# A change to a kernel

A Trainium2 kernel in raw Bass. Each change is traced through the code before it is run; then its result is given, and at the end why.

## The inputs

From the reference program:

~~~python
D_MODEL = 2048
BATCH = 1
SEQ = 256
DEPTH = 1
PLE_DIM = 256
EPS = 1e-6
GM_CHUNK = 128
GM_GROUP_DIM = 128
GM_GROUPS = D_MODEL // 256
GM_WIDTH = GM_GROUPS * GM_GROUP_DIM
DN_HEAD_DIM = 128
DN_HEADS = D_MODEL // DN_HEAD_DIM
DN_WIDTH = DN_HEADS * DN_HEAD_DIM
DN_CONV = 4
DN_CHUNK = 64
D_FF = ((-(-(8 * D_MODEL) // 3) + 255) // 256) * 256
IN_SIZES = (2 * GM_WIDTH, 3 * DN_WIDTH, DN_WIDTH, DN_HEADS, DN_HEADS, 2 * D_MODEL)
IN_WIDTH = sum(IN_SIZES)
IN_SPLIT_POINTS = tuple(int(c) for c in np.cumsum(IN_SIZES)[:-1])
kernel_name = "hybrid_gmlp_gated_deltanet_block"
~~~

The reference program's inputs, by name, type and shape:

~~~text
x: float32 [1, 256, 2048]
p: float32 [1, 1, 256, 256]
norm_mix: float32 [1, 2048]
w_in: float32 [1, 2048, 14368]
gm_v_norm: float32 [1, 1024]
gm_w_s: float32 [1, 8, 128, 128]
gm_b_s: float32 [1, 8, 128]
dn_conv_w: float32 [1, 4, 6144]
dn_a_log: float32 [1, 16]
dn_dt_bias: float32 [1, 16]
dn_out_norm: float32 [1, 128]
w_branch_a: float32 [1, 1024, 2048]
w_branch_b: float32 [1, 2048, 2048]
w_out: float32 [1, 2048, 2048]
norm_ffn: float32 [1, 2048]
w_gate_up: float32 [1, 2048, 11264]
w_down: float32 [1, 5632, 2048]
ple_norm: float32 [1, 2048]
w_ple_gate: float32 [1, 2048, 2048]
w_ple_proj: float32 [1, 256, 2048]
norm_final: float32 [2048]
~~~

## The kernel

This version passes the check below. Parts that the changes do not touch are left out, as marked.

~~~python
import itertools
import numpy as np
import concourse.bass as bass
from concourse import mybir
F32 = mybir.dt.float32
F32R = mybir.dt.float32r
ACT = mybir.ActivationFunctionType
ALU = mybir.AluOpType
ds = bass.ds
P = 128
SEQ = 256
D = 2048
TILES = SEQ // P
KD = D // P
HEADS = 16
GROUP = 4
NGROUPS = HEADS // GROUP
# ... lines 18 to 23 left out
WIDE = 512
HALF_K = 4
WIDE_K = 2
RING = 4
LEAD = 3
EPS = 1e-6
# ... lines 30 to 44 left out
MB = D // WIDE
PLAN = [("v", 1, 2 * HWIDE, (1, 1)), ("qkvz", NGROUPS, GH, (4, 4)), ("u", 1, 4 * HID, (2, 2)),
# ... lines 47 to 57 left out
for _name, _n, _low in (("qkvz", 8 * NGROUPS, 7 * NGROUPS), ("u", 4, 4), ("ffn", 2 * FB, 2 * FB)):
# ... lines 59 to 65 left out
def build(nc, win, wba, wa, wb, wo, wgu, wd, wpg, wpp, xT_d, xk_d, pT_d, cols_d, hv_d, gmw_d, gmb_d, fin_d, out_d):
# ... lines 67 to 70 left out
    def at(name, shape, dt, offset=None):
        size = int(np.prod(shape[1:])) * 4
        if offset is None:
            offset = cursor[0]
            cursor[0] += (size + 31) // 32 * 32
        return nc.alloc_sbuf_tensor_at(name, shape, dt, offset=offset)
    def sem(name):
        return nc.alloc_semaphore(name)
    raw = at("raw", [P, RING, HALF_K, COLS], F32)
    whi = at("whi", [P, RING, HALF_K, COLS], F32R)
    wlo = at("wlo", [P, RING, HALF_K, COLS], F32R)
    xT = at("xT", [P, KD, SEQ], F32)
    ax = at("ax", [P, KD, 2, SEQ], F32R)
    ahi, alo = ax[:, :, 0], ax[:, :, 1]
    region = cursor[0]
    cursor[0] += 2 * KF * SEQ * 4
    def shared(name, shape, dt, kib):
        return at(name, shape, dt, offset=region + int(kib * 1024))
    oT = shared("oT", [P, HEADS, SEQ], F32, 0)
    conv = [shared(f"conv_{c}", [P, GROUP, SEQ], F32, 16 + 4 * n) for n, c in enumerate("qkv")]
    vbeta = shared("vbeta", [P, 8, P], F32, 36)
    kend = shared("kend", [P, GROUP, P], F32, 34)
    ktail = shared("ktail", [P, GROUP, P], F32, 42)
    qdec = shared("qdec", [P, GROUP, P], F32, 44)
    negm = shared("negm", [P, 8, P], F32, 46)
    qkT = shared("qkT", [P, 8, P], F32, 50)
    inv = shared("inv", [P, 8, P], F32, 54)
    invT = shared("invT", [P, 8, P], F32, 58)
    blk_m = shared("blk_m", [P, 32, 32], F32, 62)
    blk_x = shared("blk_x", [P, 32, 8], F32, 66)
    blk_eye = shared("blk_eye", [P, 32, 8], F32, 67)
    blk_t = shared("blk_t", [P, 32, 8], F32, 68)
    blk_xT = shared("blk_xT", [P, 8, 32], F32, 69)
    diagT = shared("diagT", [P, 8, 32], F32, 70)
    diag = shared("diag", [P, 8, 32], F32, 73)
# ... lines 106 to 112 stand in the diff
    zt = xT[:].rearrange("p k n -> p (k n)")[:, TILES * GM:TILES * (GM + WIDE)].rearrange("p (m n) -> p m n", m=TILES)
    uT = shared("uT", [P, GMT, SEQ], F32, 28)
    gb = shared("gb", [P, GROUP, SEQ], F32, 28)
    gmw = shared("gmw", [P, GMT, P], F32, 24)
    gmb = shared("gmb", [P, GMT, P], F32, 36)
    ytmp = shared("ytmp", [P, GMT, SEQ], F32, 16)
    wba_sb = shared("wba_sb", [P, KD, 48], F32, 62)
    wsp = shared("wsp", [P, KD, 112], F32R, 74)
    g1 = shared("g1", [48, SEQ], F32, 71)
    g2 = shared("g2", [48, SEQ], F32, 72)
    mask_m = shared("mask_m", [P, P], F32, 85)
    mask_q = shared("mask_q", [P, P], F32, 85.5)
    bg = shared("bg", [80, SEQ], F32, 86)
    ident = shared("ident", [P, P], F32, 87)
    ya = shared("ya", [P, GMT, 2, SEQ], F32R, 72)
    yahi, yalo = ya[:, :, 0], ya[:, :, 1]
    yb = shared("yb", [P, KD, 2, SEQ], F32R, 40)
    ybhi, yblo = yb[:, :, 0], yb[:, :, 1]
    mx = shared("mx", [P, KD, 2, SEQ], F32R, 0)
    mhi, mlo = mx[:, :, 0], mx[:, :, 1]
    fx = shared("fx", [P, KF, 2, SEQ], F32R, 0)
    fhi, flo = fx[:, :, 0], fx[:, :, 1]
    pw = shared("pw", [P, TILES, D], F32, 0)
    gfin = shared("gfin", [P, D], F32, 32)
    cols = at("cols", [P, NCOL], F32)
    eye = cols[:, C_CONV:C_CONV + P]
    ones = at("ones", [P, P], F32)
    R = at("R", [P, SEQ], F32)
    Rt = at("Rt", [P, SEQ], F32)
    hv = at("hv", [48, 3], F32)
# ... lines 143 to 148 stand in the diff
    xpart = at("xpart", [P, TILES], F32)
    xmean = at("xmean", [P, TILES], F32)
    xroot = at("xroot", [P, TILES], F32)
    preload = at("preload", [P, 3], F32)
    vsum = at("vsum", [P, 2, TILES], F32)
    vrms = at("vrms", [P, TILES], F32)
    sqsum = at("sqsum", [P, 2, SEQ], F32)
    t = [at(f"t{n}", [P, GROUP, SEQ], F32) for n in range(3)]
    praw = t[1][:, 0:PLE // P]
    sig = [t[n][:].rearrange("p (m a) n -> p m (a n)", m=TILES) for n in (0, 2)]
    squares = t[1][:].rearrange("p (m a) n -> p m (a n)", m=TILES)
    mixed = squares
    pre_at = cursor[0]
    pre = at("pre", [P, GROUP, SEQ + 4], F32)
    px = at("px", [P, PLE // P, 2, SEQ], F32R, offset=pre_at)
    phi, plo = px[:, :, 0], px[:, :, 1]
    acc = [nc.alloc_psum_tensor(f"acc{n}", [P, 2, WIDE], F32) for n in range(2)]
    ps = [nc.alloc_psum_tensor(f"ps{n}", [P, 2, WIDE], F32) for n in range(2)]
    psf = [x[:].rearrange("p a n -> p (a n)") for x in ps]
    def heads(flat, width):
        return flat.rearrange("p (h n) -> p h n", n=width)
    accv = [a[:].rearrange("p m (q n) -> p m q n", q=2) for a in acc]
    spare = [x[:].rearrange("p m (q n) -> p m q n", q=2) for x in ps]
    psv = [heads(x, SEQ) for x in psf]
    psq = [heads(x, P) for x in psf]
# ... lines 174 to 190 left out
    q_meaned, k_turned, k_summed, k_rooted, v_weighed, k_kept = (sem("q_meaned"), sem("k_turned"), sem("k_summed"), sem("k_rooted"),
# ... lines 192 to 194 left out
    vT_out, k_scaled, v_scaled = sem("vT_out"), sem("k_scaled"), sem("v_scaled")
    m_stored, m_in, x_inv, x_stored, invT_placed, inv_zero = (sem("m_stored"), sem("m_in"), sem("x_inv"), sem("x_stored"),
                                                           sem("invT_placed"), sem("inv_zero"))
    exp_done, q_folded, q_summed = sem("exp_done"), sem("q_folded"), sem("q_summed")
# ... lines 199 to 201 left out
    o_mean, o_root, o_turned, ps_free = sem("o_mean"), sem("o_root"), sem("o_turned"), sem("ps_free")
# ... lines 203 to 211 left out
    p_in, p_hi, p_lo, pw_done = sem("p_in"), sem("p_hi"), sem("p_lo"), sem("pw_done")
# ... lines 213 to 217 left out
    UNITS = ((0, WIDE), (WIDE, WIDE), (2 * WIDE, WIDE), (3 * WIDE, COLS), (3 * WIDE + COLS, COLS))
    OUT_DVE, OUT_ACT, OUT_POOL, OUT_LAST = slice(0, 704), slice(704, 1536), slice(1536, 1792), slice(1792, D)
# ... lines 220 to 247 left out
    def use_half(pe, phase, i, n, buf, first, last, h, x, rows=False, into=acc, low_first=False):
        s = n % RING
        if rows:
# ... lines 251 to 257 left out
            for kt in range(WIDE_K):
                for m in range(TILES):
                    mm = nc.tensor.matmul(into[buf][:, m], x[:, WIDE_K * h + kt, 0, m * P:(m + 1) * P], wlo_w[:, s, kt],
                                          start=False, stop=last and kt == WIDE_K - 1, skip_group_check=True)
        else:
            def high(begin, end):
                pe.wait_ge(hi_done, half_of(phase, i, n) + 1)
                for kt in range(HALF_K):
                    for m in range(2):
                        mm = times_high(acc[buf][:, m], s, kt, m, x, HALF_K * h + kt, begin and kt == 0, end and kt == HALF_K - 1)
                return mm
            def low(begin, end):
                pe.wait_ge(lo_done, half_of(phase, i, n) + 1)
                for kt in range(HALF_K):
                    for m in range(2):
                        mm = times_low(acc[buf][:, m], s, kt, m, x, HALF_K * h + kt, begin and kt == 0, end and kt == HALF_K - 1)
                return mm
            if low_first:
                low(first, False)
                mm = high(False, last)
            else:
                high(first, False)
                mm = low(False, last)
        mm.then_inc(half_used, 1)
    def use_pair(pe, phase, i, n, buf, first, last, h, x, low_first):
        def high(begin, end):
            for p in range(2):
                pe.wait_ge(hi_done, half_of(phase, i, n + p) + 1)
                for kt in range(HALF_K):
                    for m in range(2):
                        mm = times_high(acc[buf][:, m], (n + p) % RING, kt, m, x, HALF_K * (h + p) + kt,
                                        begin and p == 0 and kt == 0, end and p == 1 and kt == HALF_K - 1)
                if low_first:
                    mm.then_inc(half_used, 1)
        def low(begin, end):
            for p in range(2):
                pe.wait_ge(lo_done, half_of(phase, i, n + p) + 1)
                for kt in range(HALF_K):
                    for m in range(2):
                        mm = times_low(acc[buf][:, m], (n + p) % RING, kt, m, x, HALF_K * (h + p) + kt,
                                       begin and p == 0 and kt == 0, end and p == 1 and kt == HALF_K - 1)
                if not low_first:
                    mm.then_inc(half_used, 1)
# ... lines 301 to 323 left out
    def carry_wait(eng):
        eng.sem_inc(waits_carried, 1)
# ... lines 326 to 333 left out
    X_PARTS = (slice(0, 2), slice(2, 4), slice(4, 8), slice(8, 12), slice(12, 16))
    with nc.Block() as block:
        @block.sync
        def _(sp):
# ... lines 338 to 348 left out
            with sp.Fori(0, NGROUPS) as g:
# ... lines 350 to 376 left out
            for m in range(TILES):
# ... lines 378 to 381 left out
                last = slice(OUT_POOL.start, OUT_LAST.stop)
# ... lines 383 to 385 left out
        def _(pool):
# ... lines 387 to 411 left out
            for q in range(8):
                pool.wait_ge(x0_sq, q + 1)
                g.tensor_tensor(sqsum[:], sqsum[:], piece(t[1], q % 2), ALU.add).then_inc(sq_added, 1)
                pool.wait_ge(sq_added, q + 1)
            INV_STEPS = 63
            def invert(d, v):
                chain(g.tensor_copy(blk_x[:], blk_eye[:]), v + 1)
                pool.wait_ge(m_in, 64 * (d + 1))
                for j in range(31):
# ... lines 421 to 424 left out
                    chain(g.tensor_tensor(blk_x[:, j + 1:32, 0:c], blk_x[:, j + 1:32, 0:c], tmp, ALU.add), v + 3 + 2 * j)
                carry_wait(pool)
                g.tensor_copy(blk_xT[:], blk_x[:].rearrange("p i c -> p c i")).then_inc(x_inv, 1)
                pool.wait_ge(diagT_in, 16 * (d + 1))
                carry_wait(pool)
                for a in range(4):
                    g.tensor_copy(invT[32 * a:32 * a + 32, :, 32 * a:32 * a + 32], diagT[32 * a:32 * a + 32]).then_inc(invT_placed, 1)
                    pool.wait_ge(invT_placed, 4 * d + a + 1)
                    carry_wait(pool)
# ... lines 434 to 436 left out
            def keep_k(n):
                pool.wait_ge(conv_silu, n)
                carry_wait(pool)
                g.tensor_copy(kend[:], conv[1][:, :, P:SEQ]).then_inc(k_kept, 1)
            keep_k(1)
            v0 = 4
            with pool.Fori(0, NGROUPS - 1) as d:
                invert(d, v0 + d * INV_STEPS)
                pool.wait_ge(exp_done, d + 1)
                pool.wait_ge(diff_done, 2 * d + 2)
                load_rows(pool, d + 1, g_in)
                pool.wait_ge(delta_out, 5 * d + 3)
                keep_k(2 * d + 3)
                square_o(d)
            v0 += (NGROUPS - 1) * INV_STEPS
            invert(NGROUPS - 1, v0)
            v0 += INV_STEPS
            pool.wait_ge(conv_done, 12 * NGROUPS)
            chain(g.memset(eye, 0.0), v0 + 1)
            g.affine_select(out=eye, in_=eye, compare_op=ALU.not_equal, fill=1.0, base=0,
                            pattern=[[-1, P]], channel_multiplier=1).then_inc(eye_again, 1)
# ... lines 458 to 463 stand in the diff
            pool.dma_start(gmb[:].rearrange("p g n -> p (g n)"), gmb_d.to_broadcast([P, GM])).then_inc(gm_bias_in, 16)
            pool.wait_ge(gm_in, 16)
            g.affine_select(out=gmw[:], in_=gmw[:], compare_op=ALU.is_ge, fill=0.0, base=0,
                            pattern=[[0, GMT], [1, P]], channel_multiplier=-1).then_inc(gm_masked, 1)
            pool.wait_ge(sv_out, 1)
            pool.dma_start(xtok, xk_d).then_inc(x_again, 16)
            def residual(n):
                s = res[n]
                pool.wait_ge(sq_summed, n + 1)
                g.memset(sqsum[:], 0.0).then_inc(s["added"], 1)
                pool.wait_ge(s["added"], 1)
                for q in range(MB):
                    pool.wait_ge(s["sq"], q + 1)
                    for a in range(2):
                        g.tensor_tensor(sqsum[:], sqsum[:], piece(t[1], a), ALU.add).then_inc(s["added"], 1)
                        pool.wait_ge(s["added"], 2 * q + a + 2)
            residual(0)
            with pool.Fori(0, FB // 2) as i:
                for j in range(2):
                    pool.wait_ge(ff_silu, 2 * i + j + 1)
                    g.tensor_tensor(piece(t[1], j), piece(t[0], j), over(R[:], 2), ALU.mult).then_inc(ff_gate, 1)
# ... lines 485 to 499 left out
        def _(pe):
            mm = nc.tensor.matmul
# ... lines 502 to 513 left out
            def sum_squares(n):
                for k in range(2):
                    last = mm(psf[0][:, 0:SEQ], ones[:], sqsum[:, k], start=(k == 0), stop=(k == 1))
                last.then_inc(sq_summed, 1)
            def beta_a():
                pe.wait_ge(inv_zero, 1)
                pe.wait_ge(wba_split, 2)
                for k in range(KD):
                    last = mm(ps[1][0:112, 0], wsp[:, k], ax[:, k].rearrange("p q n -> p (q n)"), start=(k == 0), stop=(k == KD - 1))
                last.then_inc(ba_out, 1)
            def r_columns():
                pe.wait_ge(r_done, 1)
                for m in range(TILES):
                    last = mm(psf[0][:, WIDE + m:WIDE + m + 1], R[0:1, m * P:(m + 1) * P], ones[0:1, 0:1], start=True, stop=True)
                last.then_inc(rcol_out, 1)
            def tok_columns(g):
# ... lines 530 to 532 left out
                for m in range(TILES):
                    last = nc.tensor.transpose(psf[1][:, m * 80:m * 80 + 80], bg[:, m * P:(m + 1) * P], ident[0:80, 0:80])
                last.then_inc(tok_T, 1)
            def first_sum():
                pe.wait_ge(sq_added, 8)
                sum_squares(0)
            pe.wait_ge(consts_made, 1)
            for n in range(WARM):
                mm(ps[1][:, n % 2], ones[:], over(ones[:], 4), start=True, stop=True)
            pe.wait_ge(consts_made, 6)
            def x_part(c):
                return lambda: pe.wait_ge(x0_lo, c + 1)
            x_part(0)()
            def tok_tile(ap, h, m):
                return ap[:, h, m * P:(m + 1) * P]
            def turn_k(g):
                pe.wait_ge(conv_silu, 2 * g + 1)
                for m in range(TILES):
                    for h in range(GROUP):
                        last = nc.tensor.transpose(psq[0][:, 4 * m + h], tok_tile(conv[1], h, m), ident[:])
                last.then_inc(k_turned, 1)
# ... lines 554 to 563 stand in the diff
                    pe.wait_ge(ps_free, 1)
                else:
                    pe.wait_ge(delta_act, 3 * g)
                pe.wait_ge(conv_silu, 2 * g + 1)
                for m in range(TILES):
                    for h in range(GROUP):
                        last = mm(psq[1][:, 4 * m + h], tok_tile(conv[1], h, m), tok_tile(conv[1], h, m), start=True, stop=True)
                last.then_inc(gram_m_out, 1)
            def gram_q(g):
                pe.wait_ge(conv_silu, 2 * g + 2)
                pe.wait_ge(negm_done, g + 1)
                for m in range(TILES):
                    for h in range(GROUP):
                        last = mm(psq[1][:, 4 * m + h], tok_tile(conv[1], h, m), tok_tile(conv[0], h, m), start=True, stop=True)
                last.then_inc(gram_q_out, 1)
            def transpose_v(d):
                pe.wait_ge(convv_silu, d + 1)
                pe.wait_ge(qkT_done, d + 1)
                for m in range(TILES):
                    for h in range(GROUP):
                        last = nc.tensor.transpose(psq[1][:, 4 * m + h], tok_tile(conv[2], h, m), ident[:])
# ... lines 585 to 592 stand in the diff
                        last = mm(ps[0][top:top + 32, a, 32 * x:32 * x + 32], negm[low:low + 32, x, top:top + 32],
                                  diagT[low:low + 32, x], start=True, stop=True)
                last.then_inc(merge_out, 1)
            def merge32_b(d):
                pe.wait_ge(merge_act, 5 * d + 2)
                pe.wait_ge(diag_turned, d + 1)
                pe.wait_ge(v_scaled, 2 * d + 2)
                carry_wait(pe)
                for x in range(8):
                    for a, (top, low) in enumerate(PAIRS):
                        mm(ps[1][top:top + 32, a, 32 * x:32 * x + 32], diag[top:top + 32, x],
                           p32[top:top + 32, x], start=True, stop=True)
                    last = mm(ps[1][32:64, 0, 256 + 32 * x:288 + 32 * x], p32[0:32, x], diag[0:32, x], start=True, stop=True)
                last.then_inc(merge_out, 1)
            def merge64_a(d):
                pe.wait_ge(invT_placed, 4 * d + 4)
                pe.wait_ge(merge_dve, 4 * d + 2)
                pe.wait_ge(merge_act, 5 * d + 5)
                carry_wait(pe)
                for x in range(8):
                    last = mm(ps[0][0:64, 0, 64 * x:64 * x + 64], negm[64:128, x, 0:64], invT[64:128, x, 64:128], start=True, stop=True)
                last.then_inc(merge_out, 1)
            def merge64_b(d):
                pe.wait_ge(merge_dve, 4 * d + 3)
                carry_wait(pe)
                for x in range(8):
                    last = mm(ps[0][0:64, 1, 64 * x:64 * x + 64], inv[0:64, x, 0:64], p64[:, x], start=True, stop=True)
                last.then_inc(merge_out, 1)
            def first_tile(d):
                pe.wait_ge(merge_dve, 4 * d + 4)
                for h in range(GROUP):
# ... lines 624 to 629 stand in the diff
                last.then_inc(delta_out, 1)
            def keys_state(d):
                pe.wait_ge(k_kept, d + 1)
                pe.wait_ge(delta_dve, 2 * d + 1)
                for h in range(GROUP):
# ... lines 635 to 640 stand in the diff
                last.then_inc(delta_out, 1)
            def outputs(d):
                pe.wait_ge(delta_act, 3 * d + 2)
                pe.wait_ge(qdec_done, d + 1)
                for h in range(GROUP):
                    mm(psq[1][:, 2 * h], qkT[:, h], vnew[:, h], start=True, stop=True)
                    mm(psq[1][:, 2 * h + 1], qkT[:, 4 + h], vnew[:, 4 + h], start=True, stop=False)
                    last = mm(psq[1][:, 2 * h + 1], qdec[:, h], state[:, h], start=False, stop=True)
                last.then_inc(delta_out, 1)
            def turn_o(d):
                pe.wait_ge(o_scaled, d + 1)
                if not isinstance(d, int):
                    pe.wait_ge(k_scaled, d + 2)
                for x in range(8):
                    last = nc.tensor.transpose(psq[0][:, x], t[2][:, x // 2, x % 2 * P:(x % 2 + 1) * P], ident[:])
                last.then_inc(o_turned, 1)
# ... lines 657 to 663 stand in the diff
                def put(n, f, *a):
                    if n0 <= n < n0 + width:
                        steps.setdefault(n - n0, []).append(lambda: f(*a))
                if g is not None:
                    for n, f in EARLY.items():
                        put(n, f, g)
                if d is not None:
                    for n, f in FINISH.items():
                        put(n, f, d)
                if g is not None:
                    for n, f in (FIRST if isinstance(g, int) else START).items():
                        put(n, f, g)
                return steps
            def group(g, d):
                for p in range(8):
                    after = {n: (lambda fs: lambda: [f() for f in fs])(fs) for n, fs in stages(d, g, p * HID, HID).items()}
                    if p < 6:
                        gemm("qkvz", g, p * HID, HID, p % 2, p // 2, ax, after=after)
                    else:
                        gemm("qkvz", g, p * HID, HID, p % 2, p // 2, ax, rows=True, after=after, h0=(p - 6) * HID)
            gemm("v", 0, 0, HWIDE, 0, 0, ax, rows=True,
# ... lines 685 to 687 left out
            with pe.Fori(1, NGROUPS) as g:
                group(g, g - 1)
            def spatial():
                pe.wait_ge(v_normed, TILES)
                pe.wait_ge(gm_masked, 1)
                pe.wait_ge(delta_act, 3 * NGROUPS)
                for x in (4, 5, 6, 7, 0, 1, 2, 3):
                    if x == 0:
                        pe.wait_ge(ps_free, NGROUPS + 1)
                    for m in range(TILES):
                        last = mm(psv[x // 4][:, x % 4, m * P:(m + 1) * P], vg[:, m, x * P:(x + 1) * P], gmw[:, x], start=True, stop=True)
                last.then_inc(sv_out, 1)
            def last_steps(n0, width):
                return {n: (lambda fs: lambda: [f() for f in fs])(fs) for n, fs in stages(NGROUPS - 1, None, n0, width).items()}
# ... lines 702 to 705 left out
            def turn_mix(blk):
                pe.wait_ge(mix_prod, 3 * blk + 3)
                pe.wait_ge(ps_free, NGROUPS + 1 + blk)
# ... lines 709 to 720 left out
            mix(0, {2: lambda: turn_o(NGROUPS - 1), 4: spatial}, {1: operand_ready(ya_lo, 2)},
                {2 * d - 1: operand_ready(yb_lo, d + 1) for d in range(1, NGROUPS)})
# ... lines 723 to 739 left out
            def ple_sum():
                pe.wait_ge(res[1]["added"], 9)
                for m in range(TILES):
                    for k in range(2):
                        last = mm(psf[0][:, m:m + 1], sqsum[:, k, m * P:(m + 1) * P], ones[:, 0:1], start=(k == 0), stop=(k == 1))
                last.then_inc(sq_summed, 1)
            def narrow(n, k0, buf, m, begin, end):
                s = n % RING
                for kt in range(HALF_K):
# ... lines 749 to 751 left out
                    mm(o, xh, whi[:, s, kt], start=begin and kt == 0, stop=False, skip_group_check=True)
                    mm(o, xh, wlo[:, s, kt], start=False, stop=False, skip_group_check=True)
                    last = mm(o, xl, whi[:, s, kt], start=False, stop=end and kt == HALF_K - 1, skip_group_check=True)
# ... lines 755 to 797 left out
        def _(act):
# ... lines 799 to 812 left out
            def z_part(g):
                acc_full(act, "qkvz", g, 7 * HID)
                if not (isinstance(g, int) and g == 0):
                    act.wait_ge(o_scaled, g)
                    carry_wait(act)
# ... lines 818 to 823 left out
            def silu_z(g):
                act.wait_ge(part_summed, 8 * g + 8)
                carry_wait(act)
                for m in range(TILES):
                    f(zt[:, m], zt[:, m], ACT.Silu, scale=rcol[:, m:m + 1]).then_inc(z_silu, 1)
            def norm_o(d):
                act.wait_ge(o_turned, d + 1)
                f(oT[:, ds(GROUP * d, GROUP)], psv[0], ACT.Copy, scale=cols[:, C_DNO:C_DNO + 1]).then_inc(ps_free, 1)
# ... lines 832 to 855 left out
            def square_q(g):
# ... lines 857 to 863 left out
            def g_exp(d):
                rows_in(act, d)
                f(vnew[:, 4:8], gb[:, :, P:SEQ], ACT.Exp).then_inc(exp_done, 1)
            def g_store(g):
                act.wait_ge(ba_dve, 7)
                carry_wait(act)
                act.dma_start(scratch_g, bg[32:48, :]).then_inc(g_stored, 16)
            def g_load(g):
                act.wait_ge(g_stored, 16)
                carry_wait(act)
# ... lines 874 to 877 left out
            def decay_q(d):
                act.wait_ge(diff_done, 2 * d + 2)
                f(qkT[:], qkT[:], ACT.Exp).then_inc(decay_done, 1)
            def silu_v(d):
                act.wait_ge(conv_done, 12 * d + 12)
                f(conv[2][:], conv[2][:], ACT.Silu).then_inc(convv_silu, 1)
            def copy_p32(d):
                act.wait_ge(merge_out, 4 * d + 1)
                for a, top in enumerate((0, 64)):
                    f(p32[top:top + 32], heads(ps[0][top:top + 32, a, 0:256], 32), ACT.Copy).then_inc(merge_act, 1)
                act.wait_ge(diag_turned, d + 1)
                for a in range(2):
                    part = slice(32 * a, 32 * a + 32)
# ... lines 891 to 903 left out
            def o_rt(d):
                act.wait_ge(o_mean, 3 * d + 3)
                f(length[:, 2], length[:, 2], ACT.Sqrt).then_inc(o_root, 1)
            def store_m(g):
                act.wait_ge(negm_done, g + 1)
                carry_wait(act)
                for a in range(4):
                    act.dma_start(scratch_m[:, a].rearrange("x i j -> i x j"),
                                  negm[32 * a:32 * a + 32, :, 32 * a:32 * a + 32]).then_inc(m_stored, 16)
            def load_m(g):
                act.wait_ge(m_stored, 64 * (g + 1))
                carry_wait(act)
                for q in range(4):
                    act.dma_start(blk_m[32 * q:32 * q + 32].rearrange("p i j -> p (i j)"),
                                  scratch_m.rearrange("x a i j -> (x a) (i j)")).then_inc(m_in, 16)
            def store_x(d):
                act.wait_ge(x_inv, d + 1)
                carry_wait(act)
                for q in range(4):
                    act.dma_start(scratch_x[:, :, :, q].rearrange("x a c i -> (x a) c i"),
                                  blk_xT[32 * q:32 * q + 32]).then_inc(x_stored, 16)
            def load_diag(d):
                act.wait_ge(x_stored, 64 * (d + 1))
                carry_wait(act)
                act.dma_start(diagT[:], scratch_x.rearrange("x a c q i -> (a c q) x i")).then_inc(diagT_in, 16)
# ... lines 929 to 935 stand in the diff
                f(wsp[:, :, 0:48], wba_sb[:], ACT.Copy).then_inc(wba_split, 1)
            def ba_part():
                act.wait_ge(ba_out, 1)
                f(g2[:], ps[1][64:112, 0, 0:SEQ], ACT.Copy).then_inc(ba_out, 1)
            def beta_g():
                act.wait_ge(ba_dve, 1)
                f(bg[0:16, :], g1[0:16, :], ACT.Sigmoid).then_inc(ba_act, 1)
                f(hv[32:48, 2:3], hv[32:48, 1:2], ACT.Exp).then_inc(ba_act, 1)
                act.wait_ge(ba_dve, 3)
                f(g2[32:48, :], g2[32:48, :], ACT.Exp, scale=-1.0).then_inc(ba_act, 1)
                act.wait_ge(ba_act, 3)
                f(g2[32:48, :], g2[32:48, :], ACT.Ln, bias=1.0).then_inc(ba_act, 1)
            def tails():
                act.wait_ge(ba_dve, 7)
                f(bg[64:80, 0:P], bg[32:48, 0:P], ACT.Exp, bias=bg[32:48, P - 1:P], scale=-1.0).then_inc(ba_act, 1)
            def tok_exp():
                act.wait_ge(tok_done, 2)
                f(tok[:, 3], tok[:, 1], ACT.Exp).then_inc(tok_eg, 1)
            def v_block(b):
                acc_full(act, "v", 0, HWIDE * (b + 1))
                if b == 0:
                    act.wait_ge(rcol_done, 1)
                for m in range(TILES):
                    x = f(vg[:, m, WIDE * b:WIDE * (b + 1)], acc[b][:, m], ACT.Gelu, scale=rcol[:, m:m + 1])
# ... lines 960 to 965 left out
                    f(pre[:, 0:2, 4:], vg[:, m, WIDE * b:WIDE * (b + 1)].rearrange("p (a n) -> p a n", a=2), ACT.Square,
# ... lines 967 to 1002 left out
                    f(vrms[:], vrms[:], ACT.Sqrt).then_inc(v_root, 1)
                for stage in START_FIRST.get(n, ()):
                    stage(0)
            with act.Fori(1, NGROUPS) as g:
                for n in range(GH):
                    if n % HID == 0:
                        block_part((n // HID - 1) % 8, g if n else g - 1)
                    split_hi(act, "qkvz", g, n)
                    for stage in START.get(n, ()) if n < 5 else ():
                        stage(g)
                    for stage in FINISH.get(n, ()):
                        stage(g - 1)
                    for stage in START.get(n, ()) if n >= 5 else ():
                        stage(g)
            def u_block(b):
                act.wait_ge(u_scaled, b + 1)
                f(tiles(uT, b), piece(t[0], b % 2), ACT.Gelu).then_inc(u_gelu, 1)
            def yb_high(d):
                act.wait_ge(delta_out, 5 * NGROUPS)
                if d == NGROUPS - 1:
# ... lines 1023 to 1029 stand in the diff
                act.wait_ge(ya_dve, j + 1)
                f(yahi[:, 4 * j:4 * j + 4], ytmp[:, 4 * j:4 * j + 4], ACT.Copy).then_inc(ya_hi, 1)
            for n in range(PER["u"]):
                if n == 0:
                    block_part(7, NGROUPS - 1)
                if n in (4, 8, 12):
                    u_part(n // 4 - 1)
                split_hi(act, "u", 0, n)
                for stage in FINISH.get(n, ()):
                    stage(NGROUPS - 1)
                if n in (4, 8, 12):
                    u_block(n // 4 - 1)
                if n == 14:
                    yb_high(0)
                if n == 9:
                    act.wait_ge(p_in, 16)
                    f(phi, praw, ACT.Copy).then_inc(p_hi, 1)
            def mix_high(blk):
                act.wait_ge(mix_turned, blk + 1)
                f(mhi[:, ds(4 * blk, 4)], psv[0], ACT.Copy).then_inc(mix_hi, 1)
            YS = {0: (lambda: yb_high(1),), 3: (lambda: norm_o(NGROUPS - 1),), 5: (lambda: yb_high(2),), 10: (lambda: ya_high(0),),
# ... lines 1051 to 1067 left out
            o_rt(NGROUPS - 1)
# ... lines 1069 to 1114 left out
            for n in range(PER["proj"]):
                split("proj", 0, n, n + 1)
                acc_full(act, "proj", 0, n + 1)
                f(pw[:, 0, WIDE * n:WIDE * (n + 1)], (ps if n > 1 else acc)[n % 2][:, 0], ACT.Copy).then_inc(pw_low, 1)
# ... lines 1119 to 1164 left out
        def _(dve):
# ... lines 1166 to 1169 left out
            def mean(n):
                dve.wait_ge(sq_summed, n + 1)
                v.tensor_scalar(Rt[:], psf[0][:, 0:SEQ], 1.0 / D, EPS, ALU.mult, ALU.add).then_inc(mean_inv, 1)
# ... lines 1173 to 1185 left out
            def sum_parts(phase, n, buf, dst):
                dve.wait_ge(low_taken, L0[phase] + n + 1)
                v.tensor_tensor(dst, accv[buf][:, :, 0], dst, ALU.add).then_inc(part_summed, 1)
                dve.wait_ge(part_summed, E0[phase] + n + 1)
                dve.sem_inc(acc_read[buf], 1)
            def evac(p, g):
# ... lines 1192 to 1196 left out
                elif p == 7:
                    acc_full(dve, "qkvz", g, 8 * HID)
                    v.tensor_tensor(zt, acc[buf][:], zt, ALU.add).then_inc(part_summed, 1)
                else:
                    dst = piece(pre, buf)[:, :, 4:]
                    dve.wait_ge(low_taken, 7 * g + p + 1)
                    v.tensor_tensor(dst, accv[buf][:, :, 0], dst, ALU.add).then_inc(part_summed, 1)
# ... lines 1204 to 1207 left out
            def convolve(c, p, g, pair):
# ... lines 1209 to 1211 left out
                for tap in range(4):
                    for n in range(2):
# ... lines 1214 to 1219 left out
                        else:
                            dve.wait_ge(conv_mac, 36 * g + 12 * p + 6 * pair + 2 * (tap - 1) + n + 1)
                            ins = v.scalar_tensor_tensor(y, src, w, y, ALU.mult, ALU.add)
                        ins.then_inc(conv_done if tap == 3 else conv_mac, 1)
            def conv_a(c, p):
                return lambda g: convolve(c, p, g, 0)
            def conv_b(c, p):
                return lambda g: convolve(c, p, g, 1)
            def k_scale(g):
                dve.wait_ge(qk_sq, 2 * g + 1)
                x = kr[:, 0].rearrange("p m h -> p (m h)")
                v.tensor_reduce(x, t[1][:].rearrange("p h (m n) -> p (h m) n", n=P), mybir.AxisListType.X, ALU.add).then_inc(k_summed, 1)
                dve.wait_ge(k_summed, 5 * g + 1)
                v.tensor_scalar(x, x, EPS, None, ALU.add).then_inc(k_summed, 1)
                dve.wait_ge(k_summed, 5 * g + 2)
                v.reciprocal(x, x).then_inc(k_summed, 1)
                v.tensor_tensor(ktail[:], psq[0][:, 0:4], tokens(2, 0, g), ALU.mult).then_inc(k_scaled, 1)
                dve.wait_ge(k_summed, 5 * g + 3)
                v.tensor_tensor(kr[:, 1], kr[:, 0], tok[:, 4, :, ds(GROUP * g, GROUP)], ALU.mult).then_inc(k_summed, 1)
                v.scalar_tensor_tensor(kr[:, 2, 1], kr[:, 0, 1], -1.0, tok[:, 3, 1, ds(GROUP * g, GROUP)], ALU.mult, ALU.mult).then_inc(k_summed, 1)
                dve.wait_ge(k_summed, 5 * g + 5)
            def turn_squares(g):
                dve.wait_ge(qk_sq, 2 * g + 2)
# ... lines 1243 to 1252 stand in the diff
                v.tensor_tensor(qdec[:], conv[0][:, :, P:SEQ], vnew[:, 4:8, :], ALU.mult).then_inc(qdec_done, 1)
            def token(k, m, h, d):
                return tok[:, k, m, ds(GROUP * d + h, 1)]
            def tokens(k, m, d):
                return bc(tok[:, k, m, ds(GROUP * d, GROUP)], P)
            def diff_m(d):
                rows_in(dve, d)
                for m in range(TILES):
                    for h in range(GROUP):
                        x = v.scalar_tensor_tensor(negm[:, 4 * m + h], gb[:, h, m * P:(m + 1) * P], token(1, m, h, d), mask_m[:],
                                                   ALU.subtract, ALU.max)
                x.then_inc(diff_done, 1)
            def diff_q(d):
                for m in range(TILES):
                    for h in range(GROUP):
                        x = v.scalar_tensor_tensor(qkT[:, 4 * m + h], gb[:, h, m * P:(m + 1) * P], token(1, m, h, d), mask_q[:],
                                                   ALU.subtract, ALU.min)
                x.then_inc(diff_done, 1)
            def make_negm(d):
                dve.wait_ge(gram_m_out, d + 1)
# ... lines 1273 to 1278 left out
            def scale_v(d):
# ... lines 1280 to 1285 left out
            def make_qkT(d):
# ... lines 1287 to 1296 left out
            def copy_p64(d):
                dve.wait_ge(merge_out, 4 * d + 3)
                v.tensor_copy(p64[:], heads(ps[0][0:64, 0], 64)).then_inc(merge_dve, 1)
            def copy_invT64(d):
                dve.wait_ge(merge_out, 4 * d + 4)
                v.tensor_copy(invT[0:64, :, 64:128], heads(ps[0][0:64, 1], 64)).then_inc(merge_dve, 1)
            def copy_state(d):
                dve.wait_ge(delta_out, 5 * d + 2)
                v.tensor_copy(state[:], psq[0][:, 0:4]).then_inc(delta_dve, 1)
            def less_state(d):
                dve.wait_ge(delta_out, 5 * d + 3)
                for h in range(GROUP):
                    x = v.scalar_tensor_tensor(vbeta[:, 4 + h], psq[1][:, 4 + h], kr[:, 2, 1, h:h + 1], vbeta[:, 4 + h], ALU.mult, ALU.add)
                x.then_inc(delta_dve, 1)
            def o_inv(d):
                dve.wait_ge(o_squared, d + 1)
                v.tensor_reduce(length[:, 2], t[0][:].rearrange("p h (m n) -> p (h m) n", n=P), mybir.AxisListType.X, ALU.add).then_inc(o_mean, 1)
                dve.wait_ge(o_mean, 3 * d + 1)
                v.scalar_tensor_tensor(length[:, 2], length[:, 2], 1.0 / P, length[:, 0], ALU.mult, ALU.add).then_inc(o_mean, 1)
                dve.wait_ge(o_mean, 3 * d + 2)
                v.reciprocal(length[:, 2], length[:, 2]).then_inc(o_mean, 1)
            def o_scale(d):
                dve.wait_ge(o_root, d + 1)
                dve.wait_ge(z_silu, 2 * d + 2)
                for h in range(GROUP):
                    for m in range(TILES):
                        o = t[2][:, h, m * P:(m + 1) * P]
                        x = v.scalar_tensor_tensor(o, o, length[:, 2, 2 * h + m:2 * h + m + 1], zt[:, m, h * P:(h + 1) * P],
# ... lines 1325 to 1334 stand in the diff
                if g is not None:
                    for stage in (START_FIRST if isinstance(g, int) else START).get(n, ()):
                        stage(g)
                if d is not None:
                    for stage in FINISH.get(n, ()):
                        stage(d)
                if g is not None and n in CONV:
                    CONV[n](g)
            def beta_a():
                dve.wait_ge(ba_out, 2)
                for q in range(2):
                    v.tensor_tensor(g1[:], ps[1][0:48, 0, q * SEQ:(q + 1) * SEQ], g1[:] if q else g2[:], ALU.add).then_inc(ba_out, 1)
                    dve.wait_ge(ba_out, q + 3)
                v.tensor_tensor(g1[:], g1[:], R[0:48, :], ALU.mult).then_inc(ba_dve, 1)
                dve.wait_ge(ba_dve, 1)
                v.tensor_scalar(g1[32:48, :], g1[32:48, :], hv[32:48, 0:1], None, ALU.add).then_inc(ba_dve, 1)
                dve.wait_ge(ba_dve, 2)
                v.scalar_tensor_tensor(g2[32:48, :], g1[32:48, :], -1.0, g1[32:48, :], ALU.mult, ALU.max).then_inc(ba_dve, 1)
            def r_copy():
                dve.wait_ge(rcol_out, 1)
                v.tensor_copy(rcol[:], psf[0][:, WIDE:WIDE + TILES]).then_inc(rcol_done, 1)
# ... lines 1356 to 1358 left out
            def sum_g():
                dve.wait_ge(ba_act, 4)
                v.scalar_tensor_tensor(g1[32:48, :], g1[32:48, :], 0.0, g2[32:48, :], ALU.max, ALU.add).then_inc(ba_dve, 1)
# ... lines 1362 to 1364 left out
                for m in range(TILES):
                    v.tensor_tensor_scan(bg[32:48, m * P:(m + 1) * P], ones[32:48, :], g2[32:48, m * P:(m + 1) * P], 0.0,
                                         ALU.mult, ALU.add).then_inc(ba_dve, 1)
            def tok_copy():
                dve.wait_ge(tok_T, 1)
                src = psf[1][:, 0:160].rearrange("p (m c) -> p m c", m=TILES)
# ... lines 1371 to 1377 left out
                dve.sem_inc(ps_free, 1)
            def v_norm():
                dve.wait_ge(v_gelu, 8)
                v.tensor_tensor(vrms[:], vsum[:, 0], vsum[:, 1], ALU.add).then_inc(v_mean, 1)
                dve.wait_ge(v_mean, 1)
                v.tensor_scalar(vrms[:], vrms[:], 1.0 / GM, EPS, ALU.mult, ALU.add).then_inc(v_mean, 1)
# ... lines 1384 to 1389 left out
            for n in range(2 * HWIDE):
# ... lines 1391 to 1395 left out
                if n == 8:
                    dve.wait_ge(consts_made, 2)
                    v.tensor_reduce(fold[:], ident[:].rearrange("p (a i) -> p i a", a=4), mybir.AxisListType.X, ALU.add).then_inc(fold_made, 1)
# ... lines 1399 to 1414 left out
            with dve.Fori(1, NGROUPS) as g:
# ... lines 1416 to 1428 left out
            def sv_bias():
                dve.wait_ge(sv_out, 1)
                dve.wait_ge(gm_bias_in, 16)
                for x in range(GMT):
                    ins = v.scalar_tensor_tensor(ytmp[:, x].rearrange("p (m t) -> p m t", m=TILES),
                                                 psv[x // 4][:, x % 4].rearrange("p (m t) -> p m t", m=TILES), cols[:, C_GMV + x:C_GMV + x + 1],
                                                 over(gmb[:, x], TILES), ALU.mult, ALU.add)
# ... lines 1436 to 1447 left out
            for n in range(PER["u"]):
                if n in AHEAD:
                    AHEAD[n](NGROUPS - 1)
                split_lo(dve, "u", 0, n)
                steps(n, NGROUPS - 1, None)
# ... lines 1453 to 1462 left out
            o_scale(NGROUPS - 1)
# ... lines 1464 to 1468 left out
            def mix_low(blk):
# ... lines 1470 to 1473 left out
                dve.sem_inc(ps_free, 1)
            def mix(i, extra):
# ... lines 1476 to 1487 left out
                v.tensor_tensor(mixed, sig[0], sig[1], ALU.add).then_inc(mix_prod, 1)
# ... lines 1489 to 1497 left out
            def residual(n, phase, halves, gain, extra={}):
                s = res[n]
                for b in range(MB):
# ... lines 1501 to 1507 left out
                    x = xtok[:, :, WIDE * b:WIDE * (b + 1)]
                    v.tensor_tensor(x, acc[b % 2][:], x, ALU.add).then_inc(s["x"], 1)
# ... lines 1510 to 1537 left out
            for n in range(PER["proj"]):
                split("proj", 0, n, n + 1)
                acc_full(dve, "proj", 0, n + 1)
                v.tensor_copy(pw[:, 1, WIDE * n:WIDE * (n + 1)], (ps if n > 1 else acc)[n % 2][:, 1]).then_inc(pw_done, 1)
# ... lines 1542 to 1545 left out
            def ple_mean():
                dve.wait_ge(sq_summed, 3)
                v.tensor_scalar(xmean[:], psf[0][:, 0:TILES], 1.0 / D, EPS, ALU.mult, ALU.add).then_inc(mean_inv, 1)
                dve.wait_ge(mean_inv, 5)
                v.reciprocal(xmean[:], xmean[:]).then_inc(mean_inv, 1)
            def ple_add(u, m):
# ... lines 1552 to 1556 left out
                v.tensor_tensor(x, x, y, ALU.add).then_inc(ple_x, 1)
# ... lines 1558 to 1567 left out
            for u in range(3):
                v.tensor_tensor(xpart[:], xpart[:] if u else xsum[:, :, 0], xsum[:, :, u + 1], ALU.add).then_inc(fin_part, 1)
                dve.wait_ge(fin_part, u + 1)
            v.tensor_scalar(xpart[:], xpart[:], 1.0 / D, EPS, ALU.mult, ALU.add).then_inc(fin_part, 1)
            dve.wait_ge(fin_part, 4)
            for m in range(TILES):
                ple_add(4, m)
                dve.wait_ge(ple_sq, 2 * len(UNITS) - 2 + m + 1)
                v.scalar_tensor_tensor(xmean[:, m:m + 1], xsum[:, m, 4:5], 1.0 / D, xpart[:, m:m + 1], ALU.mult, ALU.add).then_inc(fin_inv, 1)
# ... lines 1577 to 1587 left out
def wide_halves(w):
    k, n = w.shape
    x = w.reshape(k // (WIDE_K * P), WIDE_K, P, n // WIDE, WIDE).transpose(3, 0, 2, 1, 4)
# ... lines 1591 to 1593 left out
def kernel(**inputs):
# ... lines 1595 to 1605 left out
    arrays = {
# ... lines 1607 to 1610 left out
        "wgu": halves(a["w_gate_up"][0]), "wd": wide_halves(a["w_down"][0]), "wpg": np.concatenate([wide_halves(a["w_ple_gate"][0][:, :3 * WIDE]), halves(a["w_ple_gate"][0][:, 3 * WIDE:])], axis=0),
# ... lines 1612 to 1628 left out
~~~

## The check

Each version is built for the chip and then run in the instruction-level simulator with its race detector on. The run must end, and the outputs must be finite and agree with the reference within bounds. A version can fail by a data race, a semaphore race, a deadlock, NaN or inf, wrong values, a read of memory that it has not written, or a refusal by the build. The simulator fills memory that was never written with NaN and refuses most reads of bytes that still belong to an earlier tile. The race detector takes semaphore waits and drains, with what follows from them, as order. Queue order serves between TensorE's matmuls and transposes, except in the row-tile case below; on another engine it does not order a compute instruction's write after an earlier compute instruction's read, whatever the distance. It also counts as data races, when nothing orders them, two engines on one PSUM bank and 32-partition quadrant, reads included; two matmuls from different row tiles of one tiling mode into one bank and quadrant; and two Pool instructions in which different Q7 cores both read or both write the same 16 partitions, the cores being counted from each operand's start partition. A wait on an engine's compute instruction covers its earlier compute instructions. Most reads of SBUF or PSUM bytes last written under another tensor's name are refused, padding included.

## Change 1, to the kernel above

~~~diff
--- before.py
+++ after.py
@@ -106,7 +106,7 @@
     vnew = shared("vnew", [P, 8, P], F32, 74)
     p32 = shared("p32", [P, 8, 32], F32, 78)
     p64 = shared("p64", [64, 8, 64], F32, 79)
-    qpart = p32[:, 0]
+    FOLD = slice(WIDE, WIDE + 8)
     state = shared("state", [P, GROUP, P], F32, 83)
     vg = xT[:].rearrange("p k n -> p (k n)")[:, 0:TILES * GM].rearrange("p (m n) -> p m n", m=TILES)
     xtok = xT[:].rearrange("p k n -> p (k n)").rearrange("p (m n) -> p m n", m=TILES)
@@ -143,6 +143,7 @@
     tok = at("tok", [P, 5, TILES, HEADS], F32)
     length = at("length", [P, 3, 8], F32)
     fold = at("fold", [P, 32], F32)
+    qpart = at("qpart", [P, 32], F32)
     kr = at("kr", [P, 4, TILES, GROUP], F32)
     rcol = at("rcol", [P, TILES], F32)
     xsum = at("xsum", [P, TILES, 5], F32)
@@ -458,6 +459,7 @@
             pool.wait_ge(vT_out, NGROUPS)
             pool.dma_start(gmw[:], gmw_d).then_inc(gm_in, 16)
             pool.wait_ge(k_scaled, NGROUPS)
+            pool.wait_ge(q_summed, 2 * NGROUPS)
             pool.dma_start(praw, pT_d).then_inc(p_in, 16)
             square_o(NGROUPS - 1)
             pool.wait_ge(delta_out, 5 * NGROUPS - 1)
@@ -554,10 +556,10 @@
             def fold_q(g):
                 pe.wait_ge(fold_made, 1)
                 pe.wait_ge(q_summed, 2 * g + 2)
-                pe.wait_ge(ps_free, g + 1)
-                parts = qpart.rearrange("p (x c) -> p x c", c=4)
+                carry_wait(pe)
+                parts = qpart[:].rearrange("p (x c) -> p x c", c=4)
                 for c in range(4):
-                    last = mm(psf[0][32 * c:32 * c + 32, 0:8], fold[:], parts[:, :, c], start=True, stop=True)
+                    last = mm(psf[0][32 * c:32 * c + 32, FOLD], fold[:], parts[:, :, c], start=True, stop=True)
                 last.then_inc(q_folded, 1)
             def gram_m(g):
                 if isinstance(g, int):
@@ -585,8 +587,8 @@
                 last.then_inc(vT_out, 1)
             PAIRS = ((0, 32), (64, 96))
             def merge32_a(d):
+                pe.wait_ge(ps_free, d + 1)
                 pe.wait_ge(diagT_in, 16 * (d + 1))
-                pe.wait_ge(q_meaned, d + 1)
                 carry_wait(pe)
                 for x in range(8):
                     for a, (top, low) in enumerate(PAIRS):
@@ -624,6 +626,7 @@
                     last = mm(psq[1][:, h], invT[:, h], vbeta[:, h], start=True, stop=True)
                 last.then_inc(delta_out, 1)
             def carry(d):
+                fold_q(d)
                 pe.wait_ge(delta_act, 3 * d + 1)
                 for h in range(GROUP):
                     last = mm(psq[0][:, h], ktail[:, h], vnew[:, h], start=True, stop=True)
@@ -635,6 +638,7 @@
                     last = mm(psq[1][:, 4 + h], kend[:, h], state[:, h], start=True, stop=True)
                 last.then_inc(delta_out, 1)
             def second_tile(d):
+                pe.wait_ge(q_meaned, d + 1)
                 pe.wait_ge(delta_dve, 2 * d + 2)
                 for h in range(GROUP):
                     last = mm(psq[0][:, 4 + h], invT[:, 4 + h], vbeta[:, 4 + h], start=True, stop=True)
@@ -657,7 +661,7 @@
             FINISH = {5: merge32_a, 6: merge32_b, 7: merge64_a, 8: merge64_b, 9: first_tile, 10: carry,
                       11: keys_state, 12: second_tile, 13: outputs, 22: turn_o}
             EARLY = {22: gram_q}
-            START = {13: turn_k, 15: gram_m, 28: lambda g: (transpose_v(g), fold_q(g))}
+            START = {13: turn_k, 15: gram_m, 28: transpose_v}
             FIRST = {5: tok_columns, 12: lambda g: (turn_k(g), gram_m(g)), 28: START[28]}
             def stages(d, g, n0, width):
                 steps = {}
@@ -929,7 +933,7 @@
             FINISH = {1: (silu_z,), 2: (store_x,), 3: (load_diag,), 6: (copy_p32,), 7: (copy_inv,), 10: (copy_v0,), 13: (copy_v1,),
                       14: (copy_o,), 16: (o_rt,), 23: (norm_o,)}
             START = {10: (silu_k,), 11: (decay_m,), 14: (square_k,), 16: (k_root,), 17: (store_m,), 18: (load_m, silu_q),
-                     20: (g_exp,), 21: (decay_q,), 22: (square_q,), 25: (silu_v,)}
+                     20: (g_exp,), 21: (decay_q,), 25: (silu_v,), 28: (square_q,)}
             START_FIRST = {**START, 13: (square_k,), 14: (), 15: (k_root,), 16: (store_m,), 17: (load_m,), 18: (silu_q,)}
             def wba_hi():
                 act.wait_ge(ba_in, 32)
@@ -1023,7 +1027,7 @@
                     act.wait_ge(ps_free, NGROUPS + 1)
                 f(ybhi[:, 4 * d:4 * d + 4], oT[:, 4 * d:4 * d + 4], ACT.Copy).then_inc(yb_hi, 1)
             def u_part(b):
-                act.wait_ge(q_meaned, NGROUPS)
+                act.wait_ge(q_summed, 2 * NGROUPS - 1)
                 act.wait_ge(gram_q_out, NGROUPS)
                 low_part("u", 0, (b + 1) * HID, b % 2, piece(t[0], b % 2))
             def ya_high(j):
@@ -1243,10 +1247,10 @@
                 v.transpose(t[1][:].rearrange("p h n -> p (h n)"), t[0][:].rearrange("p h n -> p (h n)")).then_inc(q_summed, 1)
             def sum_squares_q(g):
                 dve.wait_ge(q_summed, 2 * g + 1)
-                v.tensor_reduce(qpart, t[1][:].rearrange("p h (b n) -> p (h b) n", n=32), mybir.AxisListType.X, ALU.add).then_inc(q_summed, 1)
+                v.tensor_reduce(qpart[:], t[1][:].rearrange("p h (b n) -> p (h b) n", n=32), mybir.AxisListType.X, ALU.add).then_inc(q_summed, 1)
             def q_mean(g):
                 dve.wait_ge(q_folded, g + 1)
-                v.tensor_scalar(length[:, 0], psf[0][:, 0:8], EPS, P * EPS, ALU.add, ALU.mult).then_inc(q_meaned, 1)
+                v.tensor_scalar(length[:, 0], psf[0][:, FOLD], EPS, P * EPS, ALU.add, ALU.mult).then_inc(q_meaned, 1)
             def decay_q(g):
                 dve.wait_ge(conv_silu, 2 * g + 2)
                 dve.wait_ge(exp_done, g + 1)
@@ -1325,10 +1329,9 @@
                                                    ALU.mult, ALU.mult)
                 x.then_inc(o_scaled, 1)
             AHEAD = {5: turn_diag, 7: copy_invT32, 12: less_state}
-            FINISH = {8: (copy_p64,),
-                      9: (copy_invT64,), 11: (copy_state,), 15: (o_inv,), 18: (o_scale,)}
-            START = {10: (diff_m,), 15: (k_scale,), 16: (make_negm,), 20: (diff_q,), 22: (decay_q,), 25: (make_qkT,), 26: (turn_squares,), 27: (sum_squares_q,), 29: (scale_v,),
-                     30: (q_mean,)}
+            FINISH = {1: (turn_squares,), 2: (sum_squares_q,), 8: (copy_p64,),
+                      9: (copy_invT64,), 11: (q_mean, copy_state), 15: (o_inv,), 18: (o_scale,)}
+            START = {10: (diff_m,), 15: (k_scale,), 16: (make_negm,), 20: (diff_q,), 22: (decay_q,), 25: (make_qkT,), 29: (scale_v,)}
             START_FIRST = {**START, 14: (k_scale,), 15: (make_negm,), 16: (), 17: (diff_q,), 20: ()}
             CONV = {4: conv_a(1, 0), 9: conv_b(1, 0), 14: conv_a(0, 1), 16: conv_b(0, 1), 21: conv_a(2, 2), 24: conv_b(2, 2)}
             def steps(n, d, g):
~~~

### Trace

1. Hunks in order.
 - `qpart` stops being `p32[:, 0]`; `FOLD` names columns 512 to 519.
 - A new SBUF tensor `qpart` [P, 32] takes 128 bytes.
 - Pool waits for `q_summed` at 8 before the DMA into `praw` (part of `t[1]`).
 - `fold_q` drops `ps_free`, gains `carry_wait`, and writes `psf[0][..., FOLD]`, which is bank 1 of `ps[0]`.
 - `merge32_a` waits for `ps_free` d+1 instead of `q_meaned` d+1.
 - `carry` calls `fold_q(d)` first; `second_tile` waits for `q_meaned`; PE START 28 loses the fold.
 - ACT `square_q` moves from 22 to 28.
 - `u_part` waits for `q_summed` 7 instead of `q_meaned` 4.
 - DVE reads and writes use the new `qpart` and `FOLD`.
 - DVE `turn_squares`, `sum_squares_q` and `q_mean` move from START 26, 27, 30 to FINISH 1, 2, 11, with the index d.

2. Space. COLS is 256 from UNITS; KF is 5632/128 = 44. `raw`, `whi`, `wlo` take 49152 bytes, `xT` 16384, `ax` 32768, the region 90112: 188416. The printed small tensors from `ones` to `pre`, without `cols` but with the new 128, add 22496: 210912. The Trainium skill gives about 208 KiB usable, about 212,800 bytes, so about 1,900 bytes remain for `cols` and anything in unprinted lines. NCOL is left out, so the total cannot be closed. About 1,900 bytes is about 470 columns, while the known contents are a few hundred. Nothing printed shows an overflow.

3. Counts of the moved stages. `turn_squares(g)` and `sum_squares_q(g)` each add one to `q_summed`. Group 0 runs in loop trip g=1 (d=0), reaching 1 and 2; d=2 reaches 5 and 6 in trip g=3; d=3 reaches 7 and 8 at n=1 and n=2 of `steps(n, NGROUPS - 1, None)`. `fold_q(d)` needs 2d+2: 2, 6, 8. `q_folded` reaches d+1 and `q_meaned` d+1. All four groups run once, the last through `last_steps`. Counts agree.

4. Can the fold in bank 1 meet another accessor? Before it, `merge64_b` writes `ps[0][0:64, 1]` and DVE `copy_invT64` reads it. `first_tile`, at PE step 9, waits for `merge_dve` 4d+4, which that copy posts. `copy_p32` read both banks on ACT, and `merge64_a` waited for `merge_act` 5d+5. So bank 1 is quiet.
 During `q_mean`, DVE reads bank 1 while the `carry` matmuls write `psq[0][:, 0:4]`, bank 0. The Trainium skill makes collisions a matter of bank and quadrant, so these are apart. `keys_state` is in `ps[1]`. The next writer of bank 1 is `second_tile`, after `pe.wait_ge(q_meaned, d + 1)`. Closed.

5. Fold legality. `fold[:]` is [128, 32], each output 32 partitions by 8 columns, K=128: four column tiles, no distinct row tiles. Each has `start=True, stop=True`, so nothing accumulates and cleared bits harm nobody. The eight columns stay inside bank 1. `qpart[:]` viewed as x by 4 gives [128, 8] per c. Legal.

6. Does `merge32_a` lose protection for its writes to `ps[0]`? For d=0, `ps_free` 1 comes from `tok_copy`, before the transposed keys are read, so it does not cover `k_scale(0)` reading `psq[0][:, 0:4]`. Is that read ordered some other way? `merge32_a(0)` also waits for `diagT_in` 16. That follows `load_diag`, then `x_stored`, `x_inv`, Pool's `m_in`, ACT's `m_stored`, and `store_m`'s `act.wait_ge(negm_done, g + 1)`. On DVE `make_negm` is at 15 in the first group, after `k_scale` at 14 (16 after 15 later). A wait on an engine's compute instruction covers its earlier compute instructions, so the read is covered.
 For d=1, `ps_free` 2 is `norm_o(0)`, the ACT reader of `psv[0]`. For d=3 it needs 4, one plus `norm_o(0)` to `norm_o(2)`, the last issued in trip 3. No later value is needed, so no cycle.

7. The old `q_meaned` wait also lay between the fold's read of `qpart` inside `p32` and `copy_p32` overwriting it. With `qpart` apart this is unnecessary. Are `p32` bytes still written before reading? `merge32_b` reads partitions 0:32 and 64:96, which `copy_p32` writes, under `merge_act` 5d+2. Closed. Another effect of that wait, `scale_v` finished with `ps[1]`, is kept by `v_scaled` 2d+2 in `merge32_b`.

8. `qpart` itself. DVE writes it in `sum_squares_q`; PE reads after `q_summed` 2d+2. The next write, for d+1, comes after DVE's own `dve.wait_ge(q_folded, d + 1)`, which covers all four fold matmuls. Both directions are ordered.

9. `t[0]` lives longer. ACT's squares at step 28 wait in it until DVE step 1 of the next trip. The next writer is Pool's `square_o(d)`, whose body is left out; its input is the output that ACT copies after `delta_out` 5d+5. PE's `outputs` follows `second_tile`, which waited for `q_meaned`, hence for the fold and `turn_squares`. Thus that chain is ordered after the read. The body of `square_q` is also left out, but it moves later on its own queue; it reads `conv[0]`, next rewritten by DVE at step 14 of the following trip, after DVE has waited for `qk_sq` 2d+2.
 In the "u" phase `u_part(0)` at n=4 writes half of `t[0]`. `q_summed` 7 is exactly `turn_squares(3)`, the only new late reader. Closed.

10. `t[1]`. `sum_squares_q(d)` reads it at DVE step 2. `square_k(d+1)` writes it at ACT step 14, behind `silu_k` at 10, whose data is the convolution DVE does at 4 and 9; a wait for that covers the earlier reduce. Its lines are left out, but the consumer needs those values. `turn_squares` overwriting after `k_scale` reads is covered by `dve.wait_ge(k_summed, 5 * g + 1)`. Pool's DMA into `praw` waits for 8, after the last reduce has read. That reduce at u n=2 depends only on `turn_squares`, not on Pool's later work.

11. `length[:, 0]`: DVE queue order alone does not make the write visible to `o_inv` at 15. Is there a wait? `o_inv` waits for `o_squared` d+1, downstream of `outputs`, downstream of `second_tile`'s `q_meaned` wait. The write is covered. The next `q_mean` follows DVE's wait for `o_mean` 3d+2, posted by the reading instruction.

12. Deadlock. DVE n=11 waits in `q_mean` for PE step 10; `copy_state` right behind it waits for the later `delta_out` 5d+2 in the same step. PE step 10 needs `q_summed` from DVE n=2 and `merge_dve` from n=9, and `second_tile` at 12 needs DVE 11. DVE n=1 needs ACT 28 of the previous trip. ACT at u n=4 needs DVE n=1. All point backward.

13. Weighing: no fault emerges. The riskiest access is the fold into bank 1 of `ps[0]` amid the merge and second-tile work, closed by `merge_dve` 4d+4 before it and `q_meaned` d+1 after it. The residue is the unprinted bodies of `square_q` and `square_o` and the open space total. The forecast is a pass.

Verdict before the run: it passes the check (chance of passing: 88 in 100).

### Result

The version passed the check. It also gave the right result on a Trainium2 chip.

## Why change 1 passed

A near version failed with a data race:

~~~text
RaceCondition: Single-core race (core 0)
WRITE(t1_116) without proper synchronization with prior op READ(t1_116) which is DVE instruction #650, but this WRITE is only synchronized with DVE instructions through #645. The current op is SDMA packets on SWDGE queue 0 (qPoolDynamic) engines 0,1,2,3,4,5,6,7,8,9,10,11,12,13,14,15 (#4 on engine 0).
Prior Instruction I-11654 : DVE TensorReduce wait:S[q_summed]>=7 out=[dt.float32@qpart_104_set:[[32, 128], [1, 32]]] in=[dt.float32@t1_116_set:[[1024, 128], [32, 32], [1, 32]]] op=AluOpType.add axis=AxisListType.X  update:S[q_summed]++1
[cut]
~~~

From that version to this one:

~~~diff
--- before.py
+++ after.py
@@ -460,4 +460,5 @@
             pool.dma_start(gmw[:], gmw_d).then_inc(gm_in, 16)
             pool.wait_ge(k_scaled, NGROUPS)
+            pool.wait_ge(q_summed, 2 * NGROUPS)
             pool.dma_start(praw, pT_d).then_inc(p_in, 16)
             square_o(NGROUPS - 1)
~~~

The easiest break is the Pool DMA `pool.dma_start(praw, pT_d)`. `praw` is `t[1][:, 0:PLE // P]`, and for the last group the change moves DVE's `turn_squares` and `sum_squares_q` to n=1 and n=2 of the "u" phase. The second is a `tensor_reduce` that reads `t[1]` and posts the last increment of `q_summed`, two for each of four groups: 8.

`pool.wait_ge(k_scaled, NGROUPS)` does not order the DMA after that read, because `k_scale(3)` precedes the reduce on DVE. The added `pool.wait_ge(q_summed, 2 * NGROUPS)` does: the value 8 is posted by the reading instruction itself.

The near version lacks exactly this line. Its message names the DMA's WRITE on `qPoolDynamic` against DVE instruction #650, the TensorReduce with `wait:S[q_summed]>=7`, with order only through #645. The rule comes from the check: only waits and drains, with what follows from them, count as order here.

Before the change the reduce ran at step 27 of group 3. Likely protection there was the chain `silu_z` (waits for `part_summed`), `store_x`, `load_diag`, `diagT_in`, Pool's `invert`; where the DVE loop issues the evacuation is left out.

The wait closes no cycle, since the reduce needs `turn_squares`, which needs ACT's squares, and neither needs this DMA.

The trace in hindsight. The forecast was right. Step 10 decided it: it places the DMA into `praw` behind `q_summed` 8 and notes that the reduce does not depend on Pool's later work. The near run confirms that this wait is needed. Step 13 ranks the fold into bank 1 as riskiest; the waits it names do close that access.

The space sum recounts to 188416 + 22496 = 210912, leaving about 1,900 bytes.

Step 2 rested on the unprinted NCOL, step 9 on the bodies of `square_q` and `square_o`, step 10 on `silu_k`. The build and race detector accepting the version settle the space doubt and those orders for the checker; the chip run gave the right result.

To carry over. When the last reader of a shared buffer is moved later on its engine, check each later writer of an alias, DMAs included, for a wait on the moved reader or on a later compute instruction of its engine, direct or through other engines, or for an explicit drain of that engine. A wait on an earlier instruction of that engine does not cover it.
